# A change to a kernel

A Trainium2 kernel in raw Bass. Each change is traced through the code before it is run; then its result is given, and at the end why.

## The inputs

From the reference program:

~~~python
D_MODEL = 2048
BATCH = 1
SEQ = 256
DEPTH = 1
MIX_WIDTH = D_MODEL
RWKV_WIDTH = MIX_WIDTH // 2
RWKV_HEAD_DIM = 64
RWKV_HEADS = RWKV_WIDTH // RWKV_HEAD_DIM
DECAY_LORA = max(32, int(round(1.8 * RWKV_WIDTH ** 0.5 / 32)) * 32)
AAA_LORA = max(32, int(round(1.8 * RWKV_WIDTH ** 0.5 / 32)) * 32)
GATE_LORA = max(32, int(round(0.6 * RWKV_WIDTH ** 0.8 / 32)) * 32)
RWKV_COLS = 3 * RWKV_WIDTH + DECAY_LORA + AAA_LORA + GATE_LORA
DIFF_WIDTH = MIX_WIDTH - RWKV_WIDTH
DIFF_HEAD_DIM = 64
DIFF_V_DIM = 2 * DIFF_HEAD_DIM
DIFF_HEADS = DIFF_WIDTH // DIFF_V_DIM
DIFF_COLS = 3 * DIFF_WIDTH
IN_COLS = RWKV_COLS + DIFF_COLS
D_FF = 4 * D_MODEL
ROPE_THETA = 10000.0
Q_BLOCK = 128
LN_EPS = 1e-5
RWKV_GN_EPS = 64e-5
SUBLN_EPS = 1e-5
DEEPNORM_ALPHA = (2 * DEPTH) ** 0.25
DEEPNORM_BETA = (8 * DEPTH) ** -0.25
kernel_name = "hymba_rwkv7_diffattn_deepnorm"
~~~

The reference program's inputs, by name, type and shape:

~~~text
x: float32 [1, 256, 2048]
positions: int32 [1, 256]
w_in: float32 [1, 2048, 6432]
mu_shift: float32 [1, 3360]
rwkv_w0: float32 [1, 1024]
rwkv_w_up: float32 [1, 64, 1024]
rwkv_a0: float32 [1, 1024]
rwkv_a_up: float32 [1, 64, 1024]
rwkv_g_up: float32 [1, 160, 1024]
rwkv_k_k: float32 [1, 1024]
rwkv_k_a: float32 [1, 1024]
rwkv_r_k: float32 [1, 16, 64]
rwkv_gn_gain: float32 [1, 1024]
rwkv_gn_bias: float32 [1, 1024]
diff_lambda_q1: float32 [1, 64]
diff_lambda_k1: float32 [1, 64]
diff_lambda_q2: float32 [1, 64]
diff_lambda_k2: float32 [1, 64]
diff_subln_gain: float32 [1, 128]
w_out: float32 [1, 2048, 2048]
ln1_gain: float32 [1, 2048]
ln1_bias: float32 [1, 2048]
w_ff1: float32 [1, 2048, 8192]
w_ff2: float32 [1, 8192, 2048]
ln2_gain: float32 [1, 2048]
ln2_bias: float32 [1, 2048]
~~~

## The kernel

This version passes the check below. Parts that the changes do not touch are left out, as marked.

~~~python
import math
from contextlib import ExitStack
import numpy as np
import concourse.bass as bass
from concourse import mybir
ALU = mybir.AluOpType
ACT = mybir.ActivationFunctionType
F32 = mybir.dt.float32
F32R = mybir.dt.float32r
I32 = mybir.dt.int32
AX_X = mybir.AxisListType.X
P = 128
D = 2048
S = 256
TT_ = S // P
DFF = 4 * D
RW = D // 2
HD = 64
NB = RW // P
DH = 8
KT = D // P
C = 64
# ... lines 23 to 30 left out
UNITS = 32
# ... lines 32 to 44 left out
V_MU, V_KK, V_KA, V_RK, V_A0, V_GG, V_GB, V_SG, V_INVF, V_SIGN, V_GNEPS, V_SUBEPS, V_LNEPS = (
    0, 27, 35, 43, 51, 59, 67, 75, 76, 77, 78, 79, 80)
V_IN = 81
# ... lines 48 to 56 stand in the diff
def shape_constants():
    p, q = np.arange(P)[:, None], np.arange(P)[None, :]
    same = p // C == q // C
    out = np.zeros((P, C_ALL), np.float32)
    out[:, C_SU:C_SU + P] = same & (p < q)
# ... lines 62 to 73 stand in the diff
    out[:C, C_SUMW + 14] = 1.0
    out[C:, C_SUMW + 15] = 1.0
    out[:, C_SUMW + 30 + 7] = 1.0
    for b in range(NB):
        at = C_SEL + b * P
        out[2 * b, at:at + C] = 1.0
        out[2 * b + 1, at + C:at + P] = 1.0
        out[b, at + NB * P:at + NB * P + P] = 1.0
    return out
def build(nc, t):
    ctx = ExitStack()
    with ctx:
        BASE, SL_BYTES = 16512, 8192
        SMALL = BASE + 25 * SL_BYTES
        def at(name, slot, shape, dtype=F32, byte=0):
            return nc.alloc_sbuf_tensor_at(name, shape, dtype, offset=BASE + slot * SL_BYTES + byte)
# ... lines 90 to 101 left out
        kr = at("kr", 14, [P, NB, TT_, 2, P])
        e2 = at("e2", 16, [P, NB, S])
        bt = at("bt", 17, [P, NB, S])
        krv = at("krv", 18, [P, 3 * NB, S])
        ki = at("ki", 21, [P, NB, S])
        qk = at("qk", 22, [P, 2 * DH, S])
        xstage = at("xstage", 22, [P, KT, S])
        vd = at("vd", 24, [P, TT_, RW])
# ... lines 110 to 118 left out
        amask = at("amask", 0, [P, 3 * P])
        sm = at("sm", 0, [P, 2, 3 * P], byte=2048)
        pr = at("pr", 0, [P, 2, 3 * P], byte=5120)
        att = at("att", 1, [P, 3 * P])
        attT = at("attT", 1, [P, 3 * P], byte=1536)
        lamv = at("lamv", 1, [P, 4, HD], byte=3072)
# ... lines 125 to 138 stand in the diff
        z1 = at("z1", 22, [P, NB, TT_, P])
# ... lines 140 to 147 stand in the diff
        yf = at("yf", 20, [P, NB, S])
        gup = at("gup", 10, [P, 2, RW])
        gsq = at("gsq", 24, [P, NB, S])
        xres = at("xres", 22, [P, TT_, D])
# ... lines 152 to 156 left out
        cst = small("cst", 0, [P, C_SMALL])
# ... lines 158 to 164 left out
        mx = small("mx", 1944, [P, 2, 4])
        nmx = small("nmx", 1952, [P, 2, 4])
        sums = small("sums", 1960, [P, 2, 4])
        coef = small("coef", 1968, [P, 2, 4])
        lam = small("lam", 1976, [P, 4])
        stats = [small("stats0", 1984, [P, 4, 6]), small("stats1", 1944, [P, 4, 6])]
        moments = [small("moments0", 2008, [P, 4]), small("moments1", 1968, [P, 4])]
        ps = ctx.enter_context(nc.psum_tensor("ps", [P, 8, 512], F32))
# ... lines 173 to 190 left out
        s_rk, s_bon, s_kk, s_pl = sem("bonus_terms"), sem("bonus_sums"), sem("kk_ready"), sem("pool_step")
# ... lines 192 to 195 left out
        s_sc, s_smd, s_exp, s_at, s_atc, s_o, s_oc = (
            sem("scores_ready"), sem("masked_scores_ready"), sem("probs_ready"), sem("attention_transposed"),
            sem("attention_T_copied"), sem("head_out"), sem("head_out_copied"))
        s_attn, s_attd = sem("attention_ready"), sem("attention_step")
        s_osq, s_oss, s_ord, s_ydn = (
            sem("out_squares"), sem("out_sums"), sem("out_inverses"), sem("diff_out_ready"))
        s_init, s_px, s_xm, s_ptx, s_upd = (
# ... lines 203 to 205 left out
        s_kb, s_kbm, s_z1p, s_z1 = sem("kb_products"), sem("kb_masked"), sem("z1_products"), sem("z1_ready")
# ... lines 207 to 210 left out
        s_y, s_yc = sem("y_products"), sem("y_copied")
# ... lines 212 to 229 left out
        def over(ap, n):
            return ap.unsqueeze(1).broadcast_to([ap.shape[0], n, ap.shape[1]])
        def f(ap):
# ... lines 233 to 257 stand in the diff
            return slice(HD * hp, HD * hp + HD)
        def tok(a):
            return slice(P * a, P * a + P)
        @block.sync
        def _(sp):
            def slab(n, k, src):
                if not (isinstance(n, int) and n < NST):
                    sp.wait_ge(s_lo, n - (NST - 1))
                sp.dma_start(stage[k % NST][:, :], src).then_inc(s_stage[k % NST], 16)
# ... lines 267 to 277 left out
            sp.dma_start(vec[:, 0:V_IN], t["vecs"]).then_inc(s_vecl, 16)
            slab(2, 2, t["w_in"][2])
            sp.dma_start(wup[:, :], t["w_up"]).then_inc(s_lup, 16)
            sp.dma_start(aup[64:128, :], t["a_up"]).then_inc(s_lup, 16)
            sp.dma_start(cst[:, :], t["consts"][:, 0:C_SMALL]).then_inc(s_cst, 16)
            slab(3, 3, t["w_in"][3])
            sp.dma_start(posi[:, :], t["positions"].partition_broadcast(P)).then_inc(s_pos, 16)
            slabs(4, 0, (G_OUT - 4) // 4, t["w_in"][4:, :, :])
            for g in range(G_OUT // 4 * 4, G_OUT):
                slab(g, g, t["w_in"][g])
            sp.wait_ge(s_lo, G_OUT)
# ... lines 289 to 300 stand in the diff
            sp.wait_ge(s_sp, 2 * (NC - 1))
            sp.dma_start(gup[:, :, :], t["g_up"]).then_inc(s_gup, 16)
            sp.wait_ge(s_ydn, 4)
            for g in range(G_OUT, G_OUT + 4):
                slab(g, g, t["w_out"][g - G_OUT])
            sp.wait_ge(s_y, 4)
            sp.dma_start(xres[:, :, :], t["x"].rearrange("(a p) d -> p a d", p=P)).then_inc(s_xres, 16)
            sp.dma_start(gain1[:, :], t["ln1_gain"].partition_broadcast(P)).then_inc(s_ln1c, 16)
            sp.dma_start(bias1[:, :], t["ln1_bias"].partition_broadcast(P)).then_inc(s_ln1c, 16)
            slabs(G_OUT + 4, 0, KT // 4 - 1, t["w_out"][4:, :, :])
            slabs(G_FF1, 0, N_FF1 // 2, t["w_ff1"])
            sp.dma_start(gain2[:, :], t["ln2_gain"].partition_broadcast(P)).then_inc(s_ln2c, 16)
            sp.dma_start(bias2[:, :], t["ln2_bias"].partition_broadcast(P)).then_inc(s_ln2c, 16)
# ... lines 314 to 321 left out
        def _(pe):
            def mm(out, lhsT, rhs, start=True, stop=True):
                return pe.matmul(out, lhsT, rhs, start=start, stop=stop, skip_group_check=True)
# ... lines 325 to 369 left out
            for n in range(2 * NB):
                b, bk = n % NB, 4 + n % 4
# ... lines 372 to 382 left out
            with pe.Fori(0, NB // 4) as i:
                for jj in range(2):
                    for c in range(PER):
# ... lines 386 to 391 left out
                        if c == 2:
                            pe.wait_ge(s_rk, i * 2 + (jj + 1))
                            mm(ps[:, 6 + jj, :], BD, rkt_[:, :, :]).then_inc(s_bon, 1)
            for m in range(2):
                pe.wait_ge(s_free, 2 + N_MIX - 1 + m)
                for s in range(4):
# ... lines 398 to 400 left out
                    for j in range(4):
                        k = 4 * s + j
                        for a in range(TT_):
                            acc = ps[:, 2 * m + a, :]
                            cols = slice(512 * j, 512 * j + 512)
                            mm(acc, acthi[:, k, tok(a)], whi[w][:, cols], start=(k == 0), stop=False)
# ... lines 407 to 463 stand in the diff
                pe.wait_ge(s_sumw, 16)
                for h in range(DH):
                    last = mm(ps[0:DH, 6, 0:S], sumw[:, 37 - h:45 - h], osq[:, h, :], start=(h == 0), stop=(h == DH - 1))
                last.then_inc(s_oss, 1)
            def head_spread(p):
# ... lines 469 to 471 left out
                if p >= 2:
                    pe.wait_ge(s_ydn, p - 1)
# ... lines 474 to 478 left out
            pe.wait_ge(s_pl, 4 * NB // 2)
            level_x(0)
            for n in range(len(STEPS)):
# ... lines 482 to 488 stand in the diff
                src = [lambda b: krv[:, 2 * NB + b, :], lambda b: bt[:, b, :], lambda b: ki[:, b, :]][n // 4]
                if n >= 6:
                    pe.wait_ge(s_trc, n - 5)
                for b2 in range(2):
                    for a in range(TT_):
# ... lines 494 to 519 stand in the diff
                rw = slice(cb, cb + C)
                if c:
                    for G in range(2):
                        pe.wait_ge(s_st, 2 * (c - 1) + G + 1)
                        for j in range(4):
                            b = 4 * G + j
                            last = mm(ps[rw, 3 * G, P * j:P * j + P], kr[:, b, a, 0, rw], st[c][:, b, :])
                        last.then_inc(s_ks, 1)
                for G in range(2):
                    if c:
                        pe.wait_ge(s_zc, 2 * (c - 1) + G + 1)
                    if c:
                        pe.wait_ge(s_uc, 2 * (c - 1) + G + 1)
                    for j in range(4):
# ... lines 534 to 540 stand in the diff
                    break
                for G in range(2):
                    pe.wait_ge(s_uc, 2 * c + G + 1)
                    for j in range(4):
                        b = 4 * G + j
                        o = ps[:, 3 * G + 2, P * j:P * j + P]
                        mm(o, ktm[rw, b, a, :], vtm[rw, b, a, :], stop=False)
# ... lines 548 to 569 stand in the diff
                mm(ps[:, g, :], BD, yf[:, 2 * g:2 * g + 2, :]).then_inc(s_mean, 1)
            def square_sums(g):
                if g == 0:
# ... lines 573 to 583 left out
            def gate(g):
                for j in range(2):
                    b = 2 * g + j
                    for q in range(2):
                        last = mm(ps[:, 4 + g, S * j:S * j + S], gup[:, q, P * b:P * b + P], sg[q][:, :],
                                  start=(q == 0), stop=(q == 1))
                last.then_inc(s_gate, 1)
            pe.wait_ge(s_uc, 2 * NC)
            read_out(0)
            read_out(1)
            mean(0)
            read_out(2)
            mean(1)
            read_out(3)
            mean(2)
            square_sums(0)
            pe.wait_ge(s_gup, 16)
            gate(0)
            mean(3)
            square_sums(1)
# ... lines 604 to 655 left out
        def _(act):
            def A(out, in_, func, **kw):
                return act.activation(out, in_, func, **kw)
# ... lines 659 to 690 left out
            for n in range(2 * NB):
                b, bk = n % NB, 4 + n % 4
# ... lines 693 to 736 left out
            for m in range(2):
# ... lines 738 to 741 left out
                act.wait_ge(s_used, g + 4)
                act.wait_ge(s_rotd, N_QK)
                for a in range(TT_):
# ... lines 745 to 752 stand in the diff
                        last = A(pr[:, c, o:o + P * (a + 1)], sm[:, c, o:o + P * (a + 1)], ACT.Exp,
# ... lines 754 to 764 stand in the diff
            for n in range(12):
                act.wait_ge(s_tr, n + 1)
                dst = (vtm, btm, ktm)[n // 4]
                j = n % 4
# ... lines 769 to 777 stand in the diff
                    act.wait_ge(s_u, 2 * c + G + 1)
                    A(um[cb:cb + C, 4 * G:4 * G + 4, a, :],
# ... lines 780 to 786 stand in the diff
            copied(0)
            copied(1)
            squared(0)
# ... lines 790 to 798 left out
            act.wait_ge(s_ydn, 4)
            A(shi[0][:, :], yt[:, 0, :], ACT.Copy).then_inc(s_ahi, 1)
# ... lines 801 to 853 left out
        def _(dve):
            TTn, TS, STT = dve.tensor_tensor, dve.tensor_scalar, dve.scalar_tensor_tensor
# ... lines 856 to 912 left out
            with dve.Fori(0, NB // 4) as i:
                for jj in range(2):
                    def pair(x, o=0):
                        return x[:, bass.ds(i * 4 + (2 * jj + o), 2), :]
# ... lines 917 to 919 left out
                    for c in range(PER):
                        m, k0 = PER * jj + c, G_MIX + 2 * (PER * jj + c)
                        p0 = 2 * (m % 2)
                        if c == 1:
                            for fb in range(2):
                                b = i * 4 + (2 * jj + fb)
# ... lines 926 to 931 stand in the diff
                            dve.wait_ge(s_ew, E + 2)
                            dve.wait_ge(s_free, i * (2 * PER) + (PER * jj + 4))
                            for fb in range(2):
                                last = STT(rkt_[:, fb, :], one(krv, fb, NB), vcol(V_RK, i * 4 + (2 * jj + fb)),
                                           one(ki, fb), ALU.mult, ALU.mult)
# ... lines 937 to 940 left out
                        if c == 2:
                            dve.wait_ge(s_nrm, i * 2 + (jj + 1))
                            TS(inv[:, :, :], inv[:, :, :], 1e-12, None, ALU.max).then_inc(s_ew, 1)
                            dve.wait_ge(s_ew, E + 3)
                            dve.reciprocal(inv[:, 0, :], inv[:, 0, :]).then_inc(s_ew, 1)
# ... lines 946 to 964 left out
                        else:
# ... lines 966 to 968 left out
                            TTn(out, ps[:, p0:p0 + 2, 0:S], over(cosb[:, :], 2), ALU.mult).then_inc(s_free, 1)
                            TTn(rot[:, :, :], rot[:, :, :], over(sinb[:, :], 2), ALU.mult).then_inc(s_rotm, 1)
                            dve.wait_ge(s_rotm, i * 4 + (n + 1))
                            dve.wait_ge(s_free, i * (2 * PER) + (m + 3))
                            TTn(out, out, rot[:, :, :], ALU.add).then_inc(s_rotd, 1)
# ... lines 974 to 976 left out
            for j in range(2):
                dve.tensor_tensor_reduce(lamt[:, j, :], lamv[:, 2 * j, :], lamv[:, 2 * j + 1, :], 1.0, 0.0,
                                         ALU.mult, ALU.add, lam[:, j:j + 1]).then_inc(s_lamd, 1)
            dve.wait_ge(s_lame, 1)
            TTn(lam[:, 2:3], lam[:, 1:2], lam[:, 0:1], ALU.subtract).then_inc(s_lamd, 1)
            dve.wait_ge(s_lamd, 3)
# ... lines 983 to 1063 stand in the diff
                dve.wait_ge(s_spr, p + 1)
                y = yt[:, 2 * p:2 * p + 2, :]
                STT(y, y, col(V_G08), ps[:, 6 + p % 2, :].rearrange("p (h q) -> p h q", h=2), ALU.mult, ALU.mult
                    ).then_inc(s_ydn, 1)
            dve.wait_ge(s_gm, 3)
            dve.wait_ge(s_z1, 4)
            for c in range(NC):
                a, cb = c // 2, C * (c % 2)
                if c:
                    for G in range(2):
                        dve.wait_ge(s_ks, 2 * (c - 1) + G + 1)
# ... lines 1075 to 1132 left out
            def link(ins):
                nonlocal chain
                chain += 1
                ins.then_inc(s_lnk, 1)
                dve.wait_ge(s_lnk, chain)
# ... lines 1138 to 1203 left out
        def _(pool):
            PT = pool.tensor_tensor
            with pool.Fori(0, NB // 2) as j:
                def pair(x):
                    return x[:, bass.ds(j * 2, 2), :]
                kk, bb, kb_, e = pair(krv), pair(bt), pair(ki), pair(e2)
                kt = kr[:, bass.ds(j * 2, 2), :, 0, :]
                pool.wait_ge(s_kk, j + 1)
                PT(bb, bb, kk, ALU.mult).then_inc(s_pl, 1)
                PT(kt, kt, kk.rearrange("p b (a q) -> p b a q", a=TT_), ALU.mult).then_inc(s_pl, 1)
# ... lines 1214 to 1226 stand in the diff
                if c == 2:
                    pool.wait_ge(s_upd, updates(len(STEPS) - 1))
                PT(gm[c][:, :, :], over(BD, NB), gam[:, :, c:c + 1].broadcast_to([P, NB, P]), ALU.mult
                   ).then_inc(s_gm, 1)
            pool.wait_ge(s_hi, G_OUT + 1)
            PT(wlo[G_OUT % NHL][:, :], stage[G_OUT % NST][:, :], f(whi[G_OUT % NHL][:, :]), ALU.subtract
# ... lines 1233 to 1249 left out
def layout(inputs):
# ... lines 1251 to 1265 left out
    vecs = np.concatenate([
# ... lines 1267 to 1271 left out
        np.tile(inv_freq, 4).reshape(P, 1).astype(np.float32),
        np.tile(np.repeat(np.array([-1.0, 1.0], np.float32), 32), 2).reshape(P, 1),
        np.full((P, 1), GN_EPS, np.float32), np.full((P, 1), SUB_EPS, np.float32),
        np.full((P, 1), LN_EPS, np.float32)], axis=1)
# ... lines 1276 to 1301 left out
~~~

## The check

Each version is built for the chip and then run in the instruction-level simulator with its race detector on. The run must end, and the outputs must be finite and agree with the reference within bounds. A version can fail by a data race, a semaphore race, a deadlock, NaN or inf, wrong values, a read of memory that it has not written, or a refusal by the build. The simulator fills memory that was never written with NaN and refuses most reads of bytes that still belong to an earlier tile. The race detector takes semaphore waits and drains, with what follows from them, as order. Queue order serves between TensorE's matmuls and transposes, except in the row-tile case below; on another engine it does not order a compute instruction's write after an earlier compute instruction's read, whatever the distance. It also counts as data races, when nothing orders them, two engines on one PSUM bank and 32-partition quadrant, reads included; two matmuls from different row tiles of one tiling mode into one bank and quadrant; and two Pool instructions in which different Q7 cores both read or both write the same 16 partitions, the cores being counted from each operand's start partition. A wait on an engine's compute instruction covers its earlier compute instructions. Most reads of SBUF or PSUM bytes last written under another tensor's name are refused, padding included.

## Change 1, to the kernel above

~~~diff
--- before.py
+++ after.py
@@ -48,9 +48,11 @@
 V_OMMU, V_OMKA, V_G08 = 81, 108, 116
 V_ALL = 120
 C_SU, C_IU, C_ID, C_BD = 0, P, 2 * P, 3 * P
-C_SMALL = 4 * P
-C_LEV, C_M1T = C_SMALL, C_SMALL + 6 * P
-C_ATT = C_M1T + 128
+C_CSU, C_CIU, C_CID = 4 * P, 4 * P + C, 4 * P + 2 * C
+C_SMALL = 4 * P + 3 * C
+N_LEV = 7
+C_LEV = C_SMALL
+C_ATT = C_LEV + N_LEV * C
 C_SUMW = C_ATT + 384
 C_SEL = C_SUMW + 48
 C_ALL = C_SEL + 2 * NB * P
@@ -62,12 +64,17 @@
     out[:, C_IU:C_IU + P] = same & (p <= q)
     out[:, C_ID:C_ID + P] = p == q
     out[:, C_BD:C_BD + P] = same
+    r, e = p % C, np.arange(C)[None, :]
+    out[:, C_CSU:C_CSU + C] = r < e
+    out[:, C_CIU:C_CIU + C] = r <= e
+    out[:, C_CID:C_CID + C] = r == e
     for n in range(6):
         m = 1 << n
-        lev = (p // (2 * m) == q // (2 * m)) & (p // m % 2 == 1) & (q // m % 2 == 0)
-        out[:, C_LEV + n * P:C_LEV + (n + 1) * P] = lev
+        lower = (r // (2 * m) == e // (2 * m)) & (r // m % 2 == 1) & (e // m % 2 == 0)
+        upper = (r // (2 * m) == e // (2 * m)) & (r // m % 2 == 0) & (e // m % 2 == 1)
+        out[:, C_LEV + n * C:C_LEV + (n + 1) * C] = lower if n == 0 else lower | (r == e)
         if n == 0:
-            out[:, C_M1T:C_M1T + P] = lev.T
+            out[:, C_LEV + 6 * C:C_LEV + 7 * C] = upper
     causal = np.where(q > p, NEG, 0.0)
     out[:, C_ATT:C_ATT + P] = causal
     out[:, C_ATT + 2 * P:C_ATT + 3 * P] = causal
@@ -125,14 +132,14 @@
         lamt = at("lamt", 1, [P, 2, HD], byte=4096)
         osq = at("osq", 2, [P, DH, S])
         oinv = at("oinv", 1, [DH, S], byte=4608)
-        levc = at("levc", 3, [P, 7, P])
+        levc = at("levc", 3, [P, N_LEV, C])
         sumw = at("sumw", 3, [P, 48], byte=3584)
         sel8 = at("sel8", 3, [DH, DH, P], byte=4096)
-        AT = at("AT", 8, [P, 16, P])
-        TM = at("TM", 9, [P, 16, P])
-        XM = at("XM", 10, [P, 16, P])
-        TTh = [at("TTh0", 18, [P, 16, P]), at("TTh1", 16, [P, 16, P])]
-        kbt = [at(f"kbt{i}", 8, [P, 8, P], byte=4096 * i) for i in range(2)]
+        AT = at("AT", 18, [P, UNITS, C])
+        TM = at("TM", 13, [P, UNITS, C])
+        XM = at("XM", 10, [P, UNITS, C])
+        TT = at("TT", 16, [P, UNITS, C])
+        kbt = at("kbt", 8, [P, UNITS, C])
         vtm = at("vtm", 9, [P, NB, TT_, P])
         btm = at("btm", 10, [P, NB, TT_, P])
         ktm = at("ktm", 24, [P, NB, TT_, P])
@@ -140,8 +147,8 @@
         um = at("um", 23, [P, NB, TT_, P])
         st = [None, at("st1", 8, [P, NB, P]), at("st2", 8, [P, NB, P], byte=4096), at("st3", 11, [P, NB, P])]
         gm = [at("gm0", 20, [P, NB, P]), at("gm1", 20, [P, NB, P], byte=4096), at("gm2", 11, [P, NB, P], byte=4096)]
-        rbt = at("rbt", 4, [P, UNITS, P])
-        rkt = at("rkt", 6, [P, UNITS, P])
+        rbt = at("rbt", 4, [P, UNITS, C])
+        rkt = at("rkt", 6, [P, UNITS, C])
         sel16 = at("sel16", 21, [2 * NB, NB, P])
         ginv = at("ginv", 21, [2 * NB, S], byte=4096)
         sumg = at("sumg", 21, [P, 32], byte=5120)
@@ -233,25 +240,31 @@
             return ap.bitcast(F32)
         SU, IU, ID = cst[:, C_SU:C_SU + P], cst[:, C_IU:C_IU + P], cst[:, C_ID:C_ID + P]
         BD = cst[:, C_BD:C_BD + P]
+        CSU, CIU, CID = (cst[:, o:o + C] for o in (C_CSU, C_CIU, C_CID))
         M1, M1T = levc[:, 0, :], levc[:, 6, :]
+        def mask(ap):
+            return ap.bitcast(I32)
         def banks(a, n=2, lo=0, hi=512):
             return ps[:, a:a + n, lo:hi]
-        def units(g):
-            return [(hp * 4 + b2 * 2 + a, hp, 2 * g + b2, a) for hp in range(2) for b2 in range(2) for a in range(TT_)]
-        def quad(s):
-            return [(4 * s + j, P * j, s % 2, 2 * (s // 2) + j // 2, j % 2) for j in range(4)]
-        def TTm(u):
-            return TTh[u // 16][:, u % 16, :]
         def unit(b, hp, a):
-            return (b // 2) * 8 + hp * 4 + (b % 2) * 2 + a
+            return 4 * b + 2 * hp + a
+        def chunk_rows(c):
+            return slice(C * c, C * c + C)
+        def chunk_cols(a, c):
+            return slice(P * a + C * c, P * a + C * c + C)
         READ = 6
-        STEPS = [(half, lev, s) for half in range(2) for lv in range(6)
+        STEPS = [(lev, s) for lv in range(6)
                  for lev, s in [(lv, q) for q in range(4)] + ([(READ, lv - 1)] if 1 <= lv <= 4 else [])]
-        PER_HEAD = len(STEPS) // DH
-        def setups(n):
-            return sum(lev == 0 for _, lev, _ in STEPS[:n + 1])
+        HEAD_STEPS = 3
+        SCORES, MASKED, PROBS, WEIGHTS, TURNED, MIXED = 1, 1, 2, 3, 5, 6
+        def head_at(n, part):
+            h, r = divmod(n - part, HEAD_STEPS)
+            return h if r == 0 and 0 <= h < DH else None
         def updates(n):
-            return sum(lev not in (0, READ) for _, lev, _ in STEPS[:n + 1])
+            return sum(lev not in (0, READ) for lev, _ in STEPS[:n + 1])
+        def level_before(n):
+            lev, s = STEPS[n]
+            return STEPS.index((lev - 1, s))
         def ln_done(eng, n, a, q):
             eng.wait_ge((s_lnp, s_lnd)[a], 4 * n + q + 1)
         def hr(hp):
@@ -289,12 +302,12 @@
             sp.dma_start(amask[:, :], t["consts"][:, C_ATT:C_ATT + 3 * P]).then_inc(s_attc, 16)
             for j in range(4):
                 sp.dma_start(lamv[:, j, :], t["lam"][j:j + 1, :].partition_broadcast(P)).then_inc(s_attc, 16)
-            sp.dma_start(levc[:, :, :], t["consts"][:, C_LEV:C_LEV + 7 * P].rearrange("p (l q) -> p l q", l=7)
+            sp.dma_start(levc[:, :, :], t["consts"][:, C_LEV:C_LEV + N_LEV * C].rearrange("p (l q) -> p l q", l=N_LEV)
                          ).then_inc(s_levc, 16)
             sp.dma_start(sel8[:, :, :], t["consts"][0:DH, C_SEL + NB * P:C_SEL + 2 * NB * P]
                          .rearrange("p (h q) -> p h q", q=P)).then_inc(s_sel8, 16)
             sp.dma_start(sumw[:, :], t["consts"][:, C_SUMW:C_SUMW + 48]).then_inc(s_sumw, 16)
-            sp.wait_ge(s_kb, 4)
+            sp.wait_ge(s_kb, 2)
             sp.dma_start(sel16[:, :, :], t["consts"][0:2 * NB, C_SEL:C_SEL + NB * P]
                          .rearrange("p (h q) -> p h q", q=P)).then_inc(s_sel16, 16)
             sp.dma_start(sumg[:, :], t["consts"][:, C_SUMW:C_SUMW + 32]).then_inc(s_sumg, 16)
@@ -407,57 +420,83 @@
                             mm(acc, actlo[:, k, tok(a)], whi[w][:, cols], start=False, stop=False)
                             last = mm(acc, acthi[:, k, tok(a)], wlo[w][:, cols], start=False, stop=(k == KT - 1))
                     last.then_inc(s_used, 1)
-            def attention(h, part):
-                if part == 0:
-                    if h:
-                        pe.wait_ge(s_osq, h)
+            def scores(h):
+                if h >= 2:
+                    pe.wait_ge(s_atc, h - 1)
+                    pe.wait_ge(s_osq, h - 1)
+                for a in range(TT_):
                     for c in range(2):
-                        for a in range(TT_):
-                            o = (0, P)[a]
-                            last = mm(ps[:, 6 + c, o:o + P * (a + 1)], qk[hr(c), h, tok(a)],
-                                      qk[hr(c), DH + h, 0:P * (a + 1)])
-                    last.then_inc(s_sc, 1)
-                elif part == 4:
-                    pe.wait_ge(s_attn, h + 1)
-                    for j in range(3):
-                        last = pe.transpose(ps[:, 6, P * j:P * j + P], att[:, P * j:P * j + P], ID)
-                    last.then_inc(s_at, 1)
-                elif part == 5:
-                    pe.wait_ge(s_atc, h + 1)
-                    mm(ps[:, 7, 0:S], vd[:, 0, P * h:P * h + P], attT[:, 0:S], stop=False)
-                    mm(ps[:, 7, P:S], vd[:, 1, P * h:P * h + P], attT[:, S:3 * P], start=False).then_inc(s_o, 1)
+                        o = (0, P)[a]
+                        last = mm(ps[:, 6 + c, o:o + P * (a + 1)], qk[hr(c), h, tok(a)],
+                                  qk[hr(c), DH + h, 0:P * (a + 1)])
+                last.then_inc(s_sc, 1)
+            def turn_weights(h):
+                pe.wait_ge(s_attn, h + 1)
+                pe.wait_ge(s_smd, min(h + 2, DH))
+                for j in range(3):
+                    last = pe.transpose(ps[:, 6, P * j:P * j + P], att[:, P * j:P * j + P], ID)
+                last.then_inc(s_at, 1)
+            def mix_values(h):
+                pe.wait_ge(s_atc, h + 1)
+                mm(ps[:, 7, 0:S], vd[:, 0, P * h:P * h + P], attT[:, 0:S], stop=False)
+                mm(ps[:, 7, P:S], vd[:, 1, P * h:P * h + P], attT[:, S:3 * P], start=False).then_inc(s_o, 1)
+            def pairs_by_head(n, left, right):
+                s, bk = STEPS[n][1], 2 * (n % 3)
+                spots = [(4 * b2 + a, 2 * s + b2, a) for b2 in range(2) for a in range(TT_)]
+                for hp0, cs in ((0, (0, 1)), (1, (1, 0))):
+                    for j, b, a in spots:
+                        for c in cs:
+                            for hp, bank, (lhs, rhs) in ((hp0, bk, left), (1 - hp0, bk + 1, right)):
+                                o = C * (j + 2 * hp)
+                                last = mm(ps[chunk_rows(c), bank, o:o + C], lhs(hp, b, a, c), rhs(hp, b, a, c))
+                return last
+            def tb(hp, b, a, c):
+                return bt[hr(hp), b, chunk_cols(a, c)]
+            def tki(hp, b, a, c):
+                return ki[hr(hp), b, chunk_cols(a, c)]
+            def tk(hp, b, a, c):
+                return kr[hr(hp), b, a, 0, chunk_rows(c)]
+            def tr(hp, b, a, c):
+                return kr[hr(hp), b, a, 1, chunk_rows(c)]
+            def halves_of(n, a0, b0):
+                bk = 2 * (n % 3)
+                for c0 in range(2):
+                    for j in range(4):
+                        for c, jj, bank in ((c0, j, bk), (1 - c0, 4 + j, bk + 1)):
+                            u, rows_ = 8 * STEPS[n][1] + jj, chunk_rows(c)
+                            last = mm(ps[rows_, bank, C * j:C * j + C], a0[rows_, u, :], b0[rows_, u, :])
+                return last
             def level_x(n):
-                half, lev, s = STEPS[n]
-                bk = 2 * (n % 3)
+                lev, s = STEPS[n]
                 if n >= 3:
-                    if STEPS[n - 3][1] not in (0, READ):
+                    if STEPS[n - 3][0] not in (0, READ):
                         pe.wait_ge(s_upd, updates(n - 3))
                     else:
                         pe.wait_ge(s_xm, n - 2)
                 if lev == 0:
-                    for u, o, hp, b, a in quad(4 * half + s):
-                        mm(ps[:, bk, o:o + P], kr[hr(hp), b, a, 0, :], bt[hr(hp), b, tok(a)])
-                        last = mm(ps[:, bk + 1, o:o + P], bt[hr(hp), b, tok(a)], kr[hr(hp), b, a, 0, :])
+                    last = pairs_by_head(n, (tk, tb), (tb, tk))
                 elif lev == READ:
-                    for u, o, hp, b, a in quad(4 * half + s):
-                        mm(ps[:, bk, o:o + P], bt[hr(hp), b, tok(a)], kr[hr(hp), b, a, 1, :])
-                        last = mm(ps[:, bk + 1, o:o + P], ki[hr(hp), b, tok(a)], kr[hr(hp), b, a, 1, :])
+                    last = pairs_by_head(n, (tb, tr), (tki, tr))
                 else:
                     if lev == 1:
-                        pe.wait_ge(s_init, 4 * half + s + 1)
-                    for u, o, hp, b, a in quad(4 * half + s):
-                        last = mm(ps[:, bk, o:o + P], AT[:, u % 16, :], TM[:, u % 16, :])
+                        pe.wait_ge(s_xm, level_before(n) + 1)
+                    else:
+                        pe.wait_ge(s_upd, updates(level_before(n)))
+                    last = halves_of(n, AT, TM)
                 last.then_inc(s_px, 1)
             def level_t(n):
-                half, lev, s = STEPS[n]
-                bk = 2 * (n % 3)
+                lev, s = STEPS[n]
                 if lev in (0, READ):
                     return
                 pe.wait_ge(s_xm, n + 1)
-                for u, o, hp, b, a in quad(4 * half + s):
-                    if lev < 5:
-                        mm(ps[:, bk, o:o + P], TTm(u), XM[:, u % 16, :])
-                    last = mm(ps[:, bk + 1, o:o + P], XM[:, u % 16, :], TTm(u))
+                if lev == 5:
+                    last = halves_of(n, XM, TT)
+                else:
+                    for c0 in range(2):
+                        for j in range(8):
+                            for c, bank, a0, b0 in ((c0, 0, TT, XM), (1 - c0, 1, XM, TT)):
+                                u, rows_ = 8 * s + j, chunk_rows(c)
+                                last = mm(ps[rows_, 2 * (n % 3) + bank, C * j:C * j + C], a0[rows_, u, :], b0[rows_, u, :])
                 last.then_inc(s_ptx, 1)
             def head_sums():
                 pe.wait_ge(s_osq, DH)
@@ -482,7 +521,10 @@
                 if n + 1 < len(STEPS):
                     level_x(n + 1)
                 level_t(n)
-                attention(n // PER_HEAD, n % PER_HEAD)
+                for part, work in ((SCORES, scores), (TURNED, turn_weights), (MIXED, mix_values)):
+                    h = head_at(n, part)
+                    if h is not None:
+                        work(h)
             head_sums()
             pe.wait_ge(s_upd, updates(len(STEPS) - 1))
             for n in range(12):
@@ -494,26 +536,30 @@
                         o = P * (2 * b2 + a)
                         last = pe.transpose(ps[:, n % 6, o:o + P], src(2 * (n % 4) + b2)[:, tok(a)], ID)
                 last.then_inc(s_tr, 1)
-            def kb(g):
-                if g >= 2:
-                    pe.wait_ge(s_kbm, g - 1)
-                for ul, hp, b, a in units(g):
-                    o = P * (ul % 4)
-                    last = mm(ps[:, 4 * (g % 2) + hp, o:o + P], ki[hr(hp), b, tok(a)], kr[hr(hp), b, a, 0, :])
+            def kb(G):
+                for b2 in range(4):
+                    for a in range(TT_):
+                        for c in range(2):
+                            for hp in range(2):
+                                o, b = C * (2 * b2 + a), 4 * G + b2
+                                last = mm(ps[chunk_rows(c), 4 * G + hp, o:o + C], tki(hp, b, a, c), tk(hp, b, a, c))
                 last.then_inc(s_kb, 1)
+            def value_terms(G):
+                pe.wait_ge(s_kbm, G + 1)
+                for c0 in range(2):
+                    for j in range(8):
+                        for c, bank in ((c0, 0), (1 - c0, 1)):
+                            b, a, hp = 4 * G + 2 * bank + j // 4, j // 2 % 2, j % 2
+                            rows_ = chunk_rows(c)
+                            last = mm(ps[rows_, 4 * G + 2 + bank, C * j:C * j + C], kbt[rows_, unit(b, hp, a), :],
+                                      vtm[rows_, b, a, hr(hp)])
+                last.then_inc(s_z1p, 1)
             pe.wait_ge(s_trc, 12)
             pe.wait_ge(s_oss_read, 1)
             kb(0)
-            for g in range(4):
-                if g + 1 < 4:
-                    kb(g + 1)
-                pe.wait_ge(s_kbm, g + 1)
-                if g >= 2:
-                    pe.wait_ge(s_z1, g - 1)
-                for ul, hp, b, a in units(g):
-                    o = P * (2 * (b % 2) + a) + HD * hp
-                    last = mm(ps[:, 4 * (g % 2) + 2, o:o + HD], kbt[g % 2][:, ul, :], vtm[:, b, a, hr(hp)])
-                last.then_inc(s_z1p, 1)
+            kb(1)
+            value_terms(0)
+            value_terms(1)
             pe.wait_ge(s_z1, 4)
             for c in range(NC):
                 a, cb = c // 2, C * (c % 2)
@@ -534,7 +580,7 @@
                         b = 4 * G + j
                         for hp in range(2):
                             last = mm(ps[rw, 3 * G + 1, P * j + HD * hp:P * j + HD * hp + HD],
-                                      TTm(unit(b, hp, a))[:, rw], z1[:, b, a, hr(hp)])
+                                      TT[rw, unit(b, hp, a), :], z1[rw, b, a, hr(hp)])
                     last.then_inc(s_u, 1)
                 head_spread(c)
                 if c == NC - 1:
@@ -548,22 +594,26 @@
                         last = mm(o, btm[rw, b, a, :], um[rw, b, a, :], start=False)
                     last.then_inc(s_sp, 1)
             def read_out(g):
-                if g >= 2:
-                    pe.wait_ge(s_ydn, g + 1)
-                for b2 in range(2):
-                    b = 2 * g + b2
-                    for a in range(TT_):
-                        o = P * (2 * b2 + a)
-                        for hp in range(2):
-                            out = ps[hr(hp), 4 + g, o:o + P]
-                            u = unit(b, hp, a)
-                            mm(out, vtm[:, b, a, hr(hp)], rkt[:, u, :], stop=False)
-                            last = mm(out, um[:, b, a, hr(hp)], rbt[:, u, :], start=False)
+                if g == 2:
+                    pe.wait_ge(s_ydn, 4)
+                spots = [(2 * g + b2, a, 256 * (g % 2) + C * (2 * b2 + a)) for b2 in range(2) for a in range(TT_)]
+                for b, a, o in spots:
+                    u0 = unit(b, 0, a)
+                    for hp in range(2):
                         for cc in range(2):
-                            c = 2 * a + cc
-                            if c:
-                                last = mm(ps[:, 4 + g, o + C * cc:o + C * cc + C], st[c][:, b, :],
-                                          kr[:, b, a, 1, C * cc:C * cc + C], start=False)
+                            rows_, out = chunk_rows(cc), ps[hr(hp), 4 + 2 * (g // 2) + cc, o:o + C]
+                            mm(out, vtm[rows_, b, a, hr(hp)], rkt[rows_, u0 + 2 * hp, :],
+                               start=(b == 2 * g and a == 0), stop=False)
+                    for hp in range(2):
+                        for cc in range(2):
+                            rows_, out = chunk_rows(cc), ps[hr(hp), 4 + 2 * (g // 2) + cc, o:o + C]
+                            last = mm(out, um[rows_, b, a, hr(hp)], rbt[rows_, u0 + 2 * hp, :], start=False)
+                for b, a, o in spots:
+                    for cc in range(2):
+                        c = 2 * a + cc
+                        if c:
+                            last = mm(ps[:, 4 + 2 * (g // 2) + cc, o:o + C], st[c][:, b, :],
+                                      kr[:, b, a, 1, C * cc:C * cc + C], start=False)
                 last.then_inc(s_y, 1)
             def mean(g):
                 pe.wait_ge(s_yc, g + 1)
@@ -745,8 +795,10 @@
                     A(vd[:, a, 512 * m:512 * m + 512], ps[:, 2 * m + a, :], ACT.Copy).then_inc(s_vdc, 1)
             act.wait_ge(s_lamd, 2)
             A(lam[:, 0:2], lam[:, 0:2], ACT.Exp).then_inc(s_lame, 1)
-            for h in range(DH):
+            def probs(h):
                 act.wait_ge(s_smd, h + 1)
+                if h:
+                    act.wait_ge(s_attn, h)
                 for c in range(2):
                     for a in range(TT_):
                         o = (0, P)[a]
@@ -754,11 +806,33 @@
                                  scale=HD ** -0.5, bias=nmx[:, 0, 2 * c + a:2 * c + a + 1],
                                  accum_out=sums[:, 0, 2 * c + a:2 * c + a + 1])
                 last.then_inc(s_exp, 1)
+            def weights_turned(h):
                 act.wait_ge(s_at, h + 1)
+                if h:
+                    act.wait_ge(s_o, h)
                 A(attT[:, :], ps[:, 6, 0:3 * P], ACT.Copy).then_inc(s_atc, 1)
+            def values_mixed(h):
                 act.wait_ge(s_o, h + 1)
                 A(yt[:, h, :], ps[:, 7, 0:S], ACT.Copy).then_inc(s_oc, 1)
                 A(osq[:, h, :], ps[:, 7, 0:S], ACT.Square).then_inc(s_osq, 1)
+            def level_t(n):
+                lev, s = STEPS[n]
+                if lev in (0, READ):
+                    return
+                bk, u = 2 * (n % 3), slice(8 * s, 8 * s + 8)
+                act.wait_ge(s_ptx, updates(n))
+                if lev < 5:
+                    A(TM[:, u, :].rearrange("p u q -> p (u q)"), ps[:, bk, :], ACT.Copy)
+                    A(TT[:, u, :].rearrange("p u q -> p (u q)"), ps[:, bk + 1, :], ACT.Copy).then_inc(s_upd, 1)
+                else:
+                    A(TT[:, u, :].rearrange("p (k u) q -> p k (u q)", k=2), banks(bk, 2, 0, 256), ACT.Copy
+                      ).then_inc(s_upd, 1)
+            for n in range(len(STEPS)):
+                level_t(n)
+                for part, work in ((PROBS, probs), (TURNED, weights_turned), (MIXED, values_mixed)):
+                    h = head_at(n, part)
+                    if h is not None:
+                        work(h)
             act.wait_ge(s_oss, 1)
             A(oinv[:, :], ps[0:DH, 6, 0:S], ACT.Sqrt, scale=1.0 / P, bias=vec[0:DH, V_SUBEPS:V_SUBEPS + 1]
               ).then_inc(s_oss_read, 1)
@@ -769,9 +843,10 @@
                 A(dst[:, 2 * j:2 * j + 2, :, :].rearrange("p b a q -> p (b a q)"), ps[:, n % 6, :], ACT.Copy
                   ).then_inc(s_trc, 1)
             for g in range(4):
-                act.wait_ge(s_z1p, g + 1)
-                A(z1[:, 2 * g:2 * g + 2, :, :].rearrange("p b a q -> p (b a q)"), ps[:, 4 * (g % 2) + 2, :], ACT.Copy
-                  ).then_inc(s_z1, 1)
+                if g % 2 == 0:
+                    act.wait_ge(s_z1p, g // 2 + 1)
+                A(z1[:, 2 * g:2 * g + 2, :, :].rearrange("p b a q -> p (b a q)"), ps[:, 4 * (g // 2) + 2 + g % 2, :],
+                  ACT.Copy).then_inc(s_z1, 1)
             for c in range(NC):
                 a, cb = c // 2, C * (c % 2)
                 for G in range(2):
@@ -780,7 +855,9 @@
                       ps[cb:cb + C, 3 * G + 1, :].rearrange("p (b q) -> p b q", b=4), ACT.Copy).then_inc(s_uc, 1)
             def copied(g):
                 act.wait_ge(s_y, g + 1)
-                A(yf[:, 2 * g:2 * g + 2, :].rearrange("p b q -> p (b q)"), ps[:, 4 + g, :], ACT.Copy).then_inc(s_yc, 1)
+                A(yf[:, 2 * g:2 * g + 2, :].rearrange("p b (a c q) -> p c (b a) q", a=TT_, c=2),
+                  banks(4 + 2 * (g // 2), 2, 256 * (g % 2), 256 * (g % 2) + 256).rearrange("p c (u q) -> p c u q", q=C),
+                  ACT.Copy).then_inc(s_yc, 1)
             def squared(g):
                 act.wait_ge(s_cen, g + 1)
                 A(gsq[:, 2 * g:2 * g + 2, :], yf[:, 2 * g:2 * g + 2, :], ACT.Square).then_inc(s_gsq, 1)
@@ -926,6 +1003,7 @@
                                 last = TS(one(ki, fb), one(bt, fb), vcol(V_KA, b), vcol(V_OMKA, b), ALU.mult, ALU.add)
                             last.then_inc(s_ew, 1)
                             dve.wait_ge(s_ew, E + 1)
+                            TS(pair(bt), pair(bt), -1.0, None, ALU.mult)
                             dve.wait_ge(s_free, i * (2 * PER) + (PER * jj + 3))
                             TTn(pair(ki), K, pair(ki), ALU.mult).then_inc(s_ew, 1)
                         if c == 2:
@@ -983,81 +1061,73 @@
             TS(lam[:, 3:4], lam[:, 2:3], LAMBDA_INIT, None, ALU.subtract).then_inc(s_lamd, 1)
             dve.wait_ge(s_lamd, 4)
             ad = 0
-            def attention(h, part):
+            def att_link(ins):
                 nonlocal ad
-                def link(ins):
-                    nonlocal ad
-                    ad += 1
-                    ins.then_inc(s_attd, 1)
-                    dve.wait_ge(s_attd, ad)
-                if part == 0:
-                    dve.wait_ge(s_sc, h + 1)
-                    for c in range(2):
-                        for a in range(TT_):
-                            o = (0, P)[a]
-                            last = dve.tensor_tensor_reduce(
-                                sm[:, c, o:o + P * (a + 1)], ps[:, 6 + c, o:o + P * (a + 1)],
-                                amask[:, o:o + P * (a + 1)], 1.0, -3e38, ALU.add, ALU.max,
-                                mx[:, 0, 2 * c + a:2 * c + a + 1])
-                    link(last)
-                    TS(nmx[:, 0, :], mx[:, 0, :], -HD ** -0.5, None, ALU.mult).then_inc(s_smd, 1)
-                elif part == 3:
-                    dve.wait_ge(s_exp, h + 1)
-                    link(dve.reciprocal(coef[:, 0, :], sums[:, 0, :]))
-                    TS(coef[:, 0, 2:4], coef[:, 0, 2:4], lam[:, 3:4], None, ALU.mult)
+                ad += 1
+                ins.then_inc(s_attd, 1)
+                dve.wait_ge(s_attd, ad)
+            def masked(h):
+                dve.wait_ge(s_sc, h + 1)
+                if h:
+                    dve.wait_ge(s_exp, h)
+                for c in range(2):
                     for a in range(TT_):
                         o = (0, P)[a]
-                        last = TS(att[:, o:o + P * (a + 1)], pr[:, 0, o:o + P * (a + 1)], coef[:, 0, a:a + 1], None,
-                                  ALU.mult)
-                    link(last)
-                    for a in range(TT_):
-                        o = (0, P)[a]
-                        last = STT(att[:, o:o + P * (a + 1)], pr[:, 1, o:o + P * (a + 1)],
-                                   coef[:, 0, 2 + a:3 + a], att[:, o:o + P * (a + 1)], ALU.mult, ALU.add)
-                    last.then_inc(s_attn, 1)
+                        last = dve.tensor_tensor_reduce(
+                            sm[:, c, o:o + P * (a + 1)], ps[:, 6 + c, o:o + P * (a + 1)],
+                            amask[:, o:o + P * (a + 1)], 1.0, -3e38, ALU.add, ALU.max,
+                            mx[:, 0, 2 * c + a:2 * c + a + 1])
+                att_link(last)
+                TS(nmx[:, 0, :], mx[:, 0, :], -HD ** -0.5, None, ALU.mult).then_inc(s_smd, 1)
+            def weighted(h):
+                dve.wait_ge(s_exp, h + 1)
+                if h:
+                    dve.wait_ge(s_at, h)
+                att_link(dve.reciprocal(coef[:, 0, :], sums[:, 0, :]))
+                TS(coef[:, 0, 2:4], coef[:, 0, 2:4], lam[:, 3:4], None, ALU.mult)
+                for a in range(TT_):
+                    o = (0, P)[a]
+                    last = TS(att[:, o:o + P * (a + 1)], pr[:, 0, o:o + P * (a + 1)], coef[:, 0, a:a + 1], None,
+                              ALU.mult)
+                att_link(last)
+                for a in range(TT_):
+                    o = (0, P)[a]
+                    last = STT(att[:, o:o + P * (a + 1)], pr[:, 1, o:o + P * (a + 1)],
+                               coef[:, 0, 2 + a:3 + a], att[:, o:o + P * (a + 1)], ALU.mult, ALU.add)
+                last.then_inc(s_attn, 1)
             def level_x(n):
-                half, lev, s = STEPS[n]
-                bk, u, uh = 2 * (n % 3), slice(4 * s, 4 * s + 4), TTh[half]
-                ab = ps[:, bk, :].rearrange("p (u q) -> p u q", q=P)
-                bb = ps[:, bk + 1, :].rearrange("p (u q) -> p u q", q=P)
+                lev, s = STEPS[n]
+                bk, u = 2 * (n % 3), slice(8 * s, 8 * s + 8)
+                ab = ps[:, bk, :].rearrange("p (u q) -> p u q", q=C)
+                bb = ps[:, bk + 1, :].rearrange("p (u q) -> p u q", q=C)
                 dve.wait_ge(s_px, n + 1)
                 if lev == 0:
-                    STT(TM[:, u, :], ab, -1.0, over(M1, 4), ALU.mult, ALU.mult)
-                    STT(uh[:, u, :], bb, -1.0, over(M1T, 4), ALU.mult, ALU.mult)
-                    TTn(AT[:, u, :], bb, over(SU, 4), ALU.mult).then_inc(s_xm, 1)
+                    dve.wait_ge(s_init, s + 1)
+                    dve.copy_predicated(AT[:, u, :], mask(over(CSU, 8)), bb)
+                    dve.copy_predicated(TM[:, u, :], mask(over(M1, 8)), ab)
+                    dve.copy_predicated(TT[:, u, :], mask(over(M1T, 8)), bb).then_inc(s_xm, 1)
                 elif lev == READ:
-                    ur = slice(16 * half + 4 * s, 16 * half + 4 * s + 4)
-                    TTn(rbt[:, ur, :], ab, over(IU, 4), ALU.mult)
-                    TTn(rkt[:, ur, :], bb, over(IU, 4), ALU.mult).then_inc(s_xm, 1)
+                    TTn(rbt[:, u, :], ab, over(CIU, 8), ALU.mult)
+                    TTn(rkt[:, u, :], bb, over(CIU, 8), ALU.mult).then_inc(s_xm, 1)
                 else:
-                    TTn(XM[:, u, :], ab, over(levc[:, lev, :], 4), ALU.mult).then_inc(s_xm, 1)
-            def level_t(n):
-                half, lev, s = STEPS[n]
-                if lev in (0, READ):
-                    return
-                bk, u = 2 * (n % 3), slice(4 * s, 4 * s + 4)
-                ab = ps[:, bk, :].rearrange("p (u q) -> p u q", q=P)
-                bb = ps[:, bk + 1, :].rearrange("p (u q) -> p u q", q=P)
-                tm, tt = TM[:, u, :], TTh[half][:, u, :]
-                dve.wait_ge(s_ptx, updates(n))
-                if lev < 5:
-                    TTn(tm, tm, ab, ALU.subtract)
-                    TTn(tt, tt, bb, ALU.subtract).then_inc(s_upd, 1)
-                else:
-                    TTn(tt, bb, tt, ALU.subtract).then_inc(s_upd, 1)
+                    TTn(XM[:, u, :], banks(bk, 2, 0, 256).rearrange("p k (u q) -> p k u q", q=C),
+                        over(levc[:, lev, :], 8), ALU.mult).then_inc(s_xm, 1)
             dve.wait_ge(s_levc, 16)
             level_x(0)
             for n in range(len(STEPS)):
                 if n + 1 < len(STEPS):
                     level_x(n + 1)
-                level_t(n)
-                attention(n // PER_HEAD, n % PER_HEAD)
-            for g in range(4):
-                dve.wait_ge(s_kb, g + 1)
-                if g >= 2:
-                    dve.wait_ge(s_z1p, g - 1)
-                TTn(kbt[g % 2][:, :, :], banks(4 * (g % 2)).rearrange("p h (u q) -> p (h u) q", q=P), over(SU, 8),
-                    ALU.mult).then_inc(s_kbm, 1)
+                for part, work in ((MASKED, masked), (WEIGHTS, weighted)):
+                    h = head_at(n, part)
+                    if h is not None:
+                        work(h)
+            for G in range(2):
+                dve.wait_ge(s_kb, G + 1)
+                for hp in range(2):
+                    last = TTn(kbt[:, 16 * G:16 * G + 16, :].rearrange("p (b h a) q -> p h b a q", h=2, a=TT_)[:, hp],
+                               ps[:, 4 * G + hp, :].rearrange("p (b a q) -> p b a q", a=TT_, q=C),
+                               CSU.unsqueeze(1).unsqueeze(1).broadcast_to([P, 4, TT_, C]), ALU.mult)
+                last.then_inc(s_kbm, 1)
             dve.wait_ge(s_oss_read, 1)
             dve.reciprocal(oinv[:, :], oinv[:, :]).then_inc(s_ord, 1)
             def head_norm(p):
@@ -1214,13 +1284,13 @@
                 pool.wait_ge(s_pl, j * 4 + 2)
                 PT(bb, bb, e, ALU.mult).then_inc(s_pl, 1)
                 PT(kb_, kb_, e, ALU.mult).then_inc(s_pl, 1)
-            for q in range(8):
-                u = slice(4 * (q % 4), 4 * (q % 4) + 4)
-                n = STEPS.index((q // 4, 0, q % 4))
-                pool.wait_ge(s_xm, n + 1)
-                PT(TM[:, u, :], TM[:, u, :], over(ID, 4), ALU.add)
-                tt = TTh[q // 4][:, u, :]
-                PT(tt, tt, over(ID, 4), ALU.add).then_inc(s_init, 1)
+            pool.wait_ge(s_bon, NB // 2)
+            pool.wait_ge(s_pl, 2 * NB)
+            for s in range(4):
+                u = slice(8 * s, 8 * s + 8)
+                for x in (AT, TM, TT):
+                    last = pool.tensor_copy(x[:, u, :], over(CID, 8))
+                last.then_inc(s_init, 1)
             for c in range(3):
                 if c == 0:
                     pool.wait_ge(s_tr, 4)
~~~

### Trace

1. Hunks in order.
- Constants: adds CSU, CIU, CID (64 wide); C_SMALL goes from 512 to 704 columns; level masks become 7×64.
- SBUF map: AT to slot 18, TM to slot 13, XM slot 10, one TT in slot 16, kbt slot 8, all [P,32,64]; rbt, rkt halve.
- Helpers: `mask`, `unit = 4b+2hp+a`, STEPS without halves, `head_at`, `level_before`.
- Sync: levc load; `s_kb` wait 4 to 2.
- TensorE: scores, turn_weights, mix_values on banks 6, 7; 64×64 tiled matmuls on banks 0-5; kb, value_terms, read_out.
- ScalarE: probs and copies split; takes over `level_t`; z1 and yf copies.
- VectorE: negates bt; masked, weighted; `copy_predicated`; XM multiply; kbt.
- Pool: seeds AT, TM, TT with CID, increments `s_init`.

2. Space. Each [P,32,64] fp32 tensor is 8192 bytes, one slot. levc is 1792 bytes, below sumw at 3584. SMALL = 16512 + 25×8192 = 221312. cst grows by 192 columns while the offsets of the other small tensors are not changed by the diff. Does cst overlap its neighbour? The `small` helper and the tensors after cst are left out.

3. STEPS has 24 + 4 = 28 entries: level 0 at 0-3, level 1 at 4-7, READ0 at 8, level 2 at 9-12, READ1 13, level 3 14-17, READ2 18, level 4 19-22, READ3 23, level 5 24-27. For h=7, scores fall at n=22, turn at 26, mix at 27, all below 28. `s_px` and `s_xm` increment once per step, so waits on n+1 match; `updates(27)` = 20.

4. Attention order. At n=3h+5, head h turns; at 3h+6 it mixes; at 3h+7 scores(h+2) runs; scores(h+1) ran at 3h+4. turn_weights(0) writes bank 6 after `s_smd ≥ 2`, so masked(1) has read it. mix_values(0) writes bank 7 later in the same queue, covered. scores(2) waits `s_atc ≥ 1`, `s_osq ≥ 1`, closing ScalarE's reads of banks 6 and 7. masked(1) at n=4 waits `s_exp ≥ 1` before rewriting sm, mx, nmx. probs(1) at n=5 waits `s_attn ≥ 1` (weighted(0), n=3). weighted(1) at n=6 waits `s_at ≥ 1` (TensorE, n=5). weights_turned(1) waits `s_o ≥ 1`. On TensorE, level_x(n+1) waits `s_upd` for step n−2 or earlier, and ScalarE reaches that without later TensorE work. No cycle appears.

5. Row tiles in scores: c=0 goes to bank 6, c=1 to bank 7. mix_values is a full-row matmul. Separate banks close this.

6. Row tiles in `pairs_by_head`. The row tile is hr(hp), the output quadrants are chunk_rows(c). First pass: left with hp=0 into bk, right with hp=1 into bk+1, c = 0, 1. Second pass: left with hp=1 into bk, right with hp=0 into bk+1, c = 1, 0. Bank bk, rows of c=0, is therefore written by row tile 0 and then by row tile 1. All are 64×64 tiles, with only `last.then_inc(s_px, 1)` at the end. The last four of pass one are (r0,bk,c0), (r1,bk+1,c0), (r0,bk,c1), (r1,bk+1,c1); pass two opens with (r1,bk,c1). That write shares bank and quadrants with (r0,bk,c1), two instructions earlier, from the other row tile. The Trainium skill, "PSUM — Partial Sum Buffer", says different row tiles must not access one bank at the same time and that software has to synchronise them. Does the passing code contain this shape? Its `quad(s)` fixes hp = s % 2 per step and each step takes its own bank pair; its `kb` puts hp in bank `4*(g%2)+hp`. Its chunk loop changes `rw` only behind waits. So it kept row tiles apart by bank or by wait. Is there indirect order? The instruction between the pair, (r1,bk+1,c1), follows (r0,bk,c1) only by queue order across row tiles, which the check does not accept. No printed wait or drain lies between the passes, so the race stands at level_x(0).

7. Reuse of a bank×quadrant by the other row tile across steps. `halves_of(4)` writes bank 2 with c=0 rows from row tile 0 and c=1 rows from row tile 1; the quadrants differ, which is allowed. level_t likewise ties row tile to quadrant, and waits `s_xm ≥ n+1`. Step n+3 waits `s_upd` or `s_xm`, which follow from TensorE's increments. kb fixes hp per bank, read_out fixes cc per bank. Only step 6 mixes row tiles in one quadrant with no wait between them.

8. Build legality of the new VectorE operands. `copy_predicated(AT[:, u, :], mask(over(CSU, 8)), bb)` has an int32 view of a mask in SBUF, one PSUM input, all from partition 0; this meets the one-PSUM-input and equal-start rules. The XM multiply pairs out [P,8,64] and in1 [P,8,64] with in0 rearranged "p k (u q) -> p k u q", shape [P,2,4,64]. Element counts are 512 each, but ranks differ. Whether the builder demands equal shapes, the Trainium skill does not say. ScalarE's `copied` uses [P,2,4,64] on both sides, and the group (b a) has strides 256 and 128, so it merges. The question on the XM multiply stays open as a possible refusal.

9. Added negation `TS(pair(bt), pair(bt), -1.0, ...)`. Its neighbour before reads bt and is covered by `s_ew ≥ E+1`. It carries no increment; the next instruction increments `s_ew`, waited as E+2 at c==2, which covers it. Pool reads bt behind `s_kk`, whose increment is left out; if later on VectorE it covers the write.

10. Pool seeds. AT in slot 18 overwrites the first third of krv (blocks 0-7), read by Pool as kk; `s_pl ≥ 16` closes those reads. TT in slot 16 overwrites e2, last read by the Pool instruction that brings `s_pl` to 16. TM in slot 13 has a left-out earlier tenant; `s_bon ≥ 4` is the wait placed for it. CID comes from cst, whose load reaches Pool only through earlier waits, plausibly via `s_bon`, since that matmul reads BD. VectorE waits `s_init ≥ s+1` before the predicated writes.

11. ScalarE `level_t` overwrites TM and TT after `s_ptx`, which follows TensorE's reads of both; level_x of the next level waits `updates(level_before(n))`. XM's rewrite follows `s_px`, later on TensorE than the previous level_t of that group: level_t(4) precedes level_x(9).

12. read_out(1) sets start on banks 4 and 5 while copied(0) may read columns 0-255 of them. `mm` of read_out(1) follows read_out(0) with no wait on `s_yc`; mean(0), which waits `s_yc ≥ 1`, comes after. ScalarE reads banks 4, 5 once `s_y ≥ 1`, while TensorE writes columns 256-511 of the same banks and quadrants. Nothing orders the two: a second PSUM bank conflict, present on every run. read_out(3) against copied(2) on banks 6, 7 repeats it, since mean(1) waits only `s_yc ≥ 2`.

13. Weighing. A build refusal (step 8), or a fault of space (step 2), would come first but rests on unknown builder behaviour or unseen lines. Step 6 gives a row-tile conflict at the first level step, and step 12 gives an unordered TensorE write against a ScalarE read in banks 4 and 5, independent of how step 6 is judged. The forecast is a data race, first expected in `pairs_by_head`, otherwise in `read_out(1)`.

Verdict before the run: it fails with a data race (chance of passing: 6 in 100).

### Result

The version failed with a data race.

~~~text
PsumBankConflict: PSUM bank conflict (core 0): PE WRITE(ps) and the earlier PE WRITE(ps) both use PSUM bank 0, partitions 64-95, and nothing orders them: the earlier instruction is PE instruction #2307 and engine PE is only synchronized with PE instructions through #2292. PSUM collision: two Tensor Engine matmuls from different row tiles (stationary operands at SBUF partitions 0 and 64, tiling mode 64x64) write the same PSUM bank quadrant (partitions 64-127 and 64-127) without ordering. The PE array runs different row tiles of one tiling mode concurrently; on trn2 this is NRT error 1004 (PSUM_COLLISION) at 4 or more fp32 columns per matmul and silently wrong sums at 1-2 columns.
Prior Instruction I-1935 :  PE Matmult out=[dt.float32@ps_set+262464:[[4096, 64], [1, 64]]] in=[dt.float32@bt_64_set+448:[[2048, 64], [1, 64]], dt.float32@kr_62_set+832:[[4096, 64], [1, 64]]] start_tensor_calc=True stop_tensor_calc=True tile_size=(64, 64) tile_position=(0, 64) 
Current Instruction I-1937 :  PE Matmult out=[dt.float32@ps_set+262272:[[4096, 64], [1, 64]]] in=[dt.float32@bt_64_set+131136:[[2048, 64], [1, 64]], dt.float32@kr_62_set+262208:[[4096, 64], [1, 64]]] start_tensor_calc=True stop_tensor_calc=True tile_size=(64, 64) tile_position=(64, 64) 
~~~

## Trying a fix

Step 6 found it: bank 0, partitions 64-95, I-1935 at position (0, 64), column 320, ends pass one; I-1937 at (64, 64), column 128, opens pass two. A completion wait between passes keeps every layout. Step 12's copied(0) and copied(2) overlaps need pairwise waits too.

~~~diff
--- before.py
+++ after.py
@@ -216,5 +216,5 @@
             sem("state_term"), sem("z_ready"), sem("u_products"), sem("u_ready"), sem("state_products"),
             sem("state_sum"), sem("state_ready"))
-        s_y, s_yc = sem("y_products"), sem("y_copied")
+        s_y, s_yc, s_hswap = sem("y_products"), sem("y_copied"), sem("head_tiles_swapped")
         s_sumg, s_sumw, s_sel8, s_sel16, s_oss_read, s_spr, s_ginv, s_bc = (
             sem("norm_windows_loaded"), sem("sum_windows_loaded"), sem("head_rows_loaded"), sem("norm_rows_loaded"), sem("out_sums_read"),
@@ -445,4 +445,7 @@
                 spots = [(4 * b2 + a, 2 * s + b2, a) for b2 in range(2) for a in range(TT_)]
                 for hp0, cs in ((0, (0, 1)), (1, (1, 0))):
+                    if hp0:
+                        last.then_inc(s_hswap, 1)
+                        pe.wait_ge(s_hswap, n + 1 - updates(n))
                     for j, b, a in spots:
                         for c in cs:
@@ -855,5 +858,5 @@
                       ps[cb:cb + C, 3 * G + 1, :].rearrange("p (b q) -> p b q", b=4), ACT.Copy).then_inc(s_uc, 1)
             def copied(g):
-                act.wait_ge(s_y, g + 1)
+                act.wait_ge(s_y, 2 * (g // 2) + 2)
                 A(yf[:, 2 * g:2 * g + 2, :].rearrange("p b (a c q) -> p c (b a) q", a=TT_, c=2),
                   banks(4 + 2 * (g // 2), 2, 256 * (g % 2), 256 * (g % 2) + 256).rearrange("p c (u q) -> p c u q", q=C),
~~~

Each of the eight calls increments `s_hswap` once, and `n + 1 - updates(n)` counts them, so pass two starts after pass one has landed. `copied(0)` now waits for `read_out(1)`, and `copied(2)` for `read_out(3)`; TensorE issues both before the `mean` that needs the copy, so no cycle arises. The remaining risks are one more semaphore, the ranks in the XM multiply, and tenants of slots 13 and 16 in left-out lines. Chance of passing: 77 in 100.

The patched version passed the check.

The pass confirms that a completion wait between the passes cures the reported fault; `pairs_by_head` gives up overlap across its two passes. The `copied` waits end the overlap of `copied(0)` with `read_out(1)`. No chip ran the patched version. The forecast puts the tenants of slots 13 and 16 in left-out lines, but slot 16's is printed: `e2 = at("e2", 16, [P, NB, S])`. Slot 13's earlier tenant is not printed. I-1935 does not quite end pass one: it is that pass's last write to bank 0, and the write to bank 1 that step 6 names as (r1,bk+1,c1) follows it.

## Why change 1 failed

The Trainium skill, "PSUM — Partial Sum Buffer", leaves it to software to keep different row tiles from one bank and quadrant at once, even at disjoint columns. It measured error 1004 at four or more fp32 columns; these matmuls write 64, so a chip is exposed too (not run). Before the change `quad(s)` fixed hp = s % 2 per step, so each bank had one row tile between waits.

The trace in hindsight. The forecast was right, and step 6 decided it. The run settles the refusal doubt of step 8, since the kernel was built with the mixed-rank XM multiply, and the patched version's pass answers step 2. Step 12's second fault was not reported by the failing run, which stopped earlier; in the patched version `copied` waits for `s_y` at 2, 2, 4, 4, so no run shows that fault alone. Steps 2, 9 and 10 rested on left-out lines: the small offsets, the `s_kk` increment, slot 13's earlier tenant and CID's route to Pool.

To carry over. When matmuls use row tiles of fewer than 128 rows, list for each PSUM bank and quadrant the start partitions of the operands whose matmuls write it. Two row tiles of one tiling mode need separate banks or quadrants, or an order between them from a semaphore wait or a drain; disjoint columns and TensorE queue order do not separate them.
